# A change to a kernel

A Trainium2 kernel in Tile. Each change is traced through the code before it is run; then its result is given, and at the end why.

## The inputs

From the reference program:

~~~python
D_MODEL = 1024
BATCH = 1
SEQ = 512
DEPTH = 1
CTX_LEN = 256
GRID_W = 64
MIX_WIDTH = D_MODEL
FOURIER_WIDTH = MIX_WIDTH // 2
LRU_WIDTH = MIX_WIDTH // 2
FOURIER_HEADS = 8
FOURIER_HEAD_DIM = FOURIER_WIDTH // FOURIER_HEADS
LRU_HEADS = 8
LRU_HEAD_DIM = LRU_WIDTH // LRU_HEADS
IN_WIDTH = FOURIER_WIDTH + 2 * LRU_WIDTH
CONV_W = 4
LRU_C = 8.0
PEER_HEADS = 8
PEER_NKEYS = 128
PEER_EXPERTS = PEER_NKEYS * PEER_NKEYS
PEER_KEY_HALF = 128
PEER_TOPK = 16
PEER_CHUNK = 128
N_MOD = 6
EPS = 1e-6
kernel_name = 'hybrid_fnet_rglru_peer_block'
_drawn_inputs = setup_inputs
def setup_inputs(seed: int = 0) -> dict:
    key = jax.random.key(seed)
    ks = jax.random.split(key, 24)
    D = D_MODEL
    def nrm(k, shape, scale):
        return jax.random.normal(k, shape, jnp.float32) * scale
    u = jax.random.uniform(ks[14], (DEPTH, 2, LRU_WIDTH), jnp.float32, minval=0.9, maxval=0.999)
    a0 = u ** (1.0 / LRU_C)
    return {
        'x': nrm(ks[0], (BATCH, SEQ, D), 1.0),
        'c': nrm(ks[1], (BATCH, D), 1.0),
        'ctx': nrm(ks[2], (BATCH, CTX_LEN, D), 1.0),
        'c_ctx': nrm(ks[3], (D,), 1.0),
        'w_mod': nrm(ks[4], (DEPTH, D, N_MOD * D), 0.5 * D ** -0.5),
        'b_mod': nrm(ks[5], (DEPTH, N_MOD * D), 0.02),
        'norm1_g': 1.0 + nrm(ks[6], (DEPTH, D), 0.02),
        'w_in': nrm(ks[7], (DEPTH, D, IN_WIDTH), D ** -0.5),
        'conv_w': nrm(ks[8], (DEPTH, CONV_W, LRU_WIDTH), CONV_W ** -0.5),
        'conv_b': nrm(ks[9], (DEPTH, LRU_WIDTH), 0.02),
        'lru_w_a': nrm(ks[10], (DEPTH, 2, LRU_HEADS, LRU_HEAD_DIM, LRU_HEAD_DIM), LRU_HEAD_DIM ** -0.5),
        'lru_b_a': nrm(ks[11], (DEPTH, 2, LRU_WIDTH), 0.02),
        'lru_w_x': nrm(ks[12], (DEPTH, 2, LRU_HEADS, LRU_HEAD_DIM, LRU_HEAD_DIM), LRU_HEAD_DIM ** -0.5),
        'lru_b_x': nrm(ks[13], (DEPTH, 2, LRU_WIDTH), 0.02),
        'lru_lambda': jnp.log(a0) - jnp.log1p(-a0),
        'fourier_out_g': 1.0 + nrm(ks[15], (DEPTH, FOURIER_WIDTH), 0.02),
        'lru_out_g': 1.0 + nrm(ks[16], (DEPTH, LRU_WIDTH), 0.02),
        'w_out': nrm(ks[17], (DEPTH, MIX_WIDTH, D), MIX_WIDTH ** -0.5),
        'norm2_g': 1.0 + nrm(ks[18], (DEPTH, D), 0.02),
        'peer_w_q': nrm(ks[19], (DEPTH, D, PEER_HEADS * 2 * PEER_KEY_HALF), D ** -0.5),
        'peer_sub_keys': nrm(ks[20], (DEPTH, PEER_HEADS, 2, PEER_NKEYS, PEER_KEY_HALF), PEER_KEY_HALF ** -0.5),
        'peer_u': nrm(ks[21], (DEPTH, PEER_EXPERTS, D), D ** -0.5),
        'peer_v': nrm(ks[22], (DEPTH, PEER_EXPERTS, D), PEER_HEADS ** -0.5),
        'final_norm_g': 1.0 + nrm(ks[23], (D,), 0.02),
    }
def setup_inputs(seed=0):
    import zlib
    import numpy as np
    out = dict(_drawn_inputs(seed))
    spreads = {}
    factors = {'ctx': 3.404,
     'norm1_g': 7.05,
     'conv_b': 7.899,
     'lru_b_a': 27.992,
     'lru_b_x': 24.215,
     'fourier_out_g': 22.073,
     'lru_out_g': 53.708,
     'norm2_g': 28.134,
     'final_norm_g': 25.378}
    for name, (base, spread) in spreads.items():
        noise = np.random.default_rng([zlib.crc32(name.encode()), seed]).standard_normal(out[name].shape)
        drawn = base * np.exp(spread * noise) if base else spread * noise
        out[name] = __import__('jax').numpy.asarray(drawn.astype(out[name].dtype))
    for name, factor in factors.items():
        out[name] = (out[name] * factor).astype(out[name].dtype)
    return out
~~~

## The kernel

This version passes the check below. Parts that the changes do not touch are left out, as marked.

~~~python
from contextlib import ExitStack
import numpy as np
import concourse.bass as bass
import concourse.tile as tile
from concourse import mybir
F32 = mybir.dt.float32
F32R = mybir.dt.float32r
F16 = mybir.dt.float16
U32 = mybir.dt.uint32
I32 = mybir.dt.int32
AF = mybir.ActivationFunctionType
ALU = mybir.AluOpType
P = 128
T = 512
C = 256
L = C + T
ND = 8
NB = 4
# ... lines 19 to 22 left out
NCAND = 50
TC = 16
TG = 96
TD = T - TG
NCH = TD // TC
NSP = 4
NV0 = 2
JG = 8
NG = P // JG
V_BMOD, V_N1, V_N2, V_FN, V_CW, V_CB, V_BA, V_BX, V_LAM, V_FG, V_LG = (
    0, 48, 56, 64, 72, 88, 92, 100, 108, 116, 120)
NV = 124
NBUF = 35
NACT = 20
NW = 8
def build(tc, xT, ctxT, c2, c2t, vecs, wm, wsh_d, wu, wf, wg, wgate, wo, wq, keys, u, v, urow, vrow,
          dft, c64, alt, sel, eye, out, dbg=None):
    nc = tc.nc
    dbg = dbg or {}
    V, S, G, PE = nc.vector, nc.scalar, nc.gpsimd, nc.tensor
    es = ExitStack()
    cpool = es.enter_context(tc.tile_pool(name="const", bufs=1))
    xpool = es.enter_context(tc.tile_pool(name="xres", bufs=1))
    raws = es.enter_context(tc.tile_pool(name="raw", bufs=2))
    wspl = es.enter_context(tc.tile_pool(name="wsplit", bufs=2))
    psum = es.enter_context(tc.tile_pool(name="psum", bufs=1, space=bass.MemoryType.PSUM))
    dpool = es.enter_context(tc.tile_pool(name="dram", bufs=1, space=bass.MemoryType.DRAM))
    def act(o, i, f, bias=None, scale=None):
        kw = {}
        if bias is not None:
            kw["bias"] = bias
        if scale is not None:
            kw["scale"] = scale
        return S.activation(o, i, f, **kw)
    def after(ins, prev, why):
        if prev is not None:
            tc.add_manual_dep(ins, prev.name,
                              mybir.DependencyInfo(mybir.DependencyClass.NoSync,
                                                   mybir.DependencyReason.DATA), reason=why)
    last = [None]
    def traced():
        return nc.cur_bb.bb.instructions
    def in_order(first, engines):
        ins = traced()
        k = next(n for n in reversed(range(len(ins))) if ins[n] is first)
        prev = {}
        for i in list(ins[k:]):
# ... lines 70 to 75 stand in the diff
        last[0] = ins
    def pst(tag="ps", n=512, dt=F32):
        return psum.tile([P, n], dt, tag=tag, name="ps_" + tag, bufs={"ps": 5, "pm": 1, "pa": 2}[tag])
    def load(ap, st=""):
        t = raws.tile([P, 2048], F32, tag="raw" + st, name="raw")
        nc.sync.dma_start(t, ap)
        return t
    lo_ins = [None]
    def split(dst, src, lo_eng=None):
        act(dst[0], src, AF.Copy)
        lo_ins[0] = (lo_eng or V).tensor_tensor(dst[1], src, dst[0].bitcast(F32), op=ALU.subtract).ins
        return dst
    def split_w(raw, h, lo_eng=None, st=""):
        return split((wspl.tile([P, 1024], F32R, tag="whi" + st, name="whi"),
                      wspl.tile([P, 1024], F32R, tag="wlo" + st, name="wlo")),
                     raw[:, h * 1024:(h + 1) * 1024], lo_eng)
    def mm3(ps, a, b, start, stop):
        PE.matmul(ps, a[0], b[0], start=start, stop=False)
        PE.matmul(ps, a[0], b[1], start=False, stop=False)
        PE.matmul(ps, a[1], b[0], start=False, stop=stop)
    def cut(pair, sl):
        return pair[0][:, sl], pair[1][:, sl]
    vec = cpool.tile([P, NV], F32, name="vec")
    first_load = nc.sync.dma_start(vec, vecs).ins
    ones = cpool.tile([P, P], F32, name="ones")
    V.memset(ones, 1.0)
    epst = cpool.tile([P, 1], F32, name="epst")
    V.memset(epst, EPS)
    mods = cpool.tile([P, 48], F32, name="mods")
    modc = cpool.tile([P, 16], F32, name="modc")
    def rsqrt(r, m, ss, n):
        tact(r, ss, AF.Abs_reciprocal_sqrt, bias=epst, scale=1.0 / n)
        V.tensor_scalar(m, ss, 1.0 / n, EPS, op0=ALU.mult, op1=ALU.add)
        V.scalar_tensor_tensor(m, m, -0.5, r, op0=ALU.mult, op1=ALU.mult)
        V.tensor_tensor(m, m, r, op=ALU.mult)
        V.scalar_tensor_tensor(r, m, 1.5, r, op0=ALU.add, op1=ALU.mult)
    x2 = [xpool.tile([P, T], F32, name=f"x{d}") for d in range(ND)]
    p1 = ExitStack()
    bp = p1.enter_context(tc.tile_pool(name="b", bufs=NBUF))
    p1c = p1.enter_context(tc.tile_pool(name="p1c", bufs=1))
    def bt(dt=F32, n=L):
        return bp.tile([P, n], dt, tag="b", name="b")
    def bt2(n):
        return bt(F32R, n), bt(F32R, n)
    cc = cpool.tile([P, ND, 2], F32, name="cc")
    nc.sync.dma_start(cc, c2t)
    sil = [p1c.tile([P, 1024], F32, name="sil"), p1c.tile([P, 1024], F32, tag="t4k", name="t4k")]
    for z in range(2):
        nc.sync.dma_start(sil[z], bass.AP(tensor=c2.tensor, offset=c2.offset + z * 1024, ap=[[0, P], [1, 1024]]))
    i2 = cpool.tile([2, 2], F32, name="i2")
    nc.sync.dma_start(i2, eye[0:2, 0:2])
    xn = [bt() for d in range(ND)]
    wsc = {}
    def load_sc(w):
        if w < 2:
            t = load(wm[w], "U")
            wsc[2 * w], wsc[2 * w + 1] = t[:, :1024], t[:, 1024:]
        else:
            for b, tag in enumerate(("whiU", "wloU")):
# ... lines 135 to 159 stand in the diff
    for z in range(2):
        for q in range(2):
            sg = bt(F32, 512)
            o = sil[z][:, q * 512:(q + 1) * 512]
            tact(sg, o, AF.Sigmoid)
            V.tensor_tensor(o, o, sg, op=ALU.mult)
# ... lines 166 to 211 stand in the diff
    shv = shT.rearrange("p (d z) -> p z d", z=2)
    hx = []
    def shift_mm(n, ds):
        for d in ds:
            PE.matmul(shp[n][:2], cc[:, d, :], wsh[d, n], start=(d == 0), stop=(d == ND - 1))
        if d == ND - 1:
            act(shr[n][:2], shp[n][:2], AF.Copy)
    def shift_cols(n):
        for d in range(4 * n, 4 * n + 4):
            PE.matmul(shT[:, 2 * d:2 * d + 2], shr[n][:2, d % 4 * P:(d % 4 + 1) * P], i2, start=True, stop=True)
# ... lines 222 to 227 stand in the diff
        hx.append(split(bt2(L), xn[d]))
        if "hx" in dbg:
            nc.sync.dma_start(dbg["hx"][d], xn[d])
    pss0 = [(pst(), pst()) for h in range(2)]
    def u_mm(pss, wps, d):
        for h in range(2):
# ... lines 234 to 241 stand in the diff
    u_mm(pss0, wpu, 0)
    shift_mm(1, range(4, ND))
    u_mm(pss0, wpu, 1)
    shift_cols(1)
    for d in range(4, ND):
# ... lines 247 to 281 stand in the diff
        for j in range(4):
            cw = vec[:, V_CW + 4 * j + k:V_CW + 4 * j + k + 1]
            cb = vec[:, V_CB + k:V_CB + k + 1]
            if j == 0:
                V.tensor_scalar(yc, pc[:, 0:C], cw, cb, op0=ALU.mult, op1=ALU.add)
                V.tensor_scalar(yx, px[:, :, 0:64], cw, cb, op0=ALU.mult, op1=ALU.add)
            else:
                V.scalar_tensor_tensor(yc, pc[:, j:j + C], cw, yc, op0=ALU.mult, op1=ALU.add)
# ... lines 290 to 338 stand in the diff
                    V.tensor_tensor_scan(r, a, xi, 0.0, op0=ALU.mult, op1=ALU.add)
                    hsum.append(r)
# ... lines 341 to 409 stand in the diff
            ps = pst()
            for t4 in range(4):
                a = cut(fs[t4], slice(k * P, (k + 1) * P))
                mm3(ps[:, :256], a, cut(dsb[s], slice(t4 * 256, (t4 + 1) * 256)), t4 == 0, t4 == 3)
            if s == 0:
                for t4 in range(4):
                    a = cut(fs[t4], slice(k * P, (k + 1) * P))
# ... lines 417 to 424 stand in the diff
        act(bs, pB[:, :256], AF.Copy)
        Y = bt(F32, 512)
# ... lines 427 to 470 stand in the diff
            nc.sync.dma_start(out[d], x2[d])
        es.close()
        return
    hp = es.enter_context(tc.tile_pool(name="h2", bufs=1))
    ap_ = es.enter_context(tc.tile_pool(name="acts", bufs=3))
    pt0 = ExitStack()
    tp = pt0.enter_context(tc.tile_pool(name="tmp", bufs=4))
    A2 = hp.tile([P, ND], F32, name="A2")
    V.tensor_scalar(A2, mods[:, 32:40], 1.0, None, op0=ALU.add)
    V.tensor_tensor(A2, A2, vec[:, V_N2:V_N2 + 8], op=ALU.mult)
    eyeR = hp.tile([P, P], F32R, name="eyeR")
    G.dma_start(eyeR, eye)
    def tmp():
        return tp.tile([P, T], F32, tag="sq", name="sq")
    def rms1024(tmp, sl, n):
        ss = pst("pa")
        for d in range(ND):
            sq = tmp()
            act(sq[:, :n], x2[d][:, sl], AF.Square)
            PE.matmul(ss[:, :n], ones, sq[:, :n], start=(d == 0), stop=(d == ND - 1))
        r = tmp()
        m = tmp()
        rsqrt(r[:, :n], m[:, :n], ss[:, :n], 1024)
        return r[:, :n]
    r = rms1024(tmp, slice(0, T), T)
    h2 = []
    for d in range(ND):
        xn = tmp()
        V.tensor_tensor(xn, x2[d], r, op=ALU.mult)
        act(xn, xn, AF.Identity, bias=mods[:, 24 + d:25 + d], scale=A2[:, d:d + 1])
        h2.append(split((hp.tile([P, T], F32R, name=f"h2h{d}"), hp.tile([P, T], F32R, name=f"h2l{d}")), xn))
        if "h2" in dbg:
            nc.sync.dma_start(dbg["h2"][d], xn)
    pt0.close()
    gx = tc.tile_pool(name="gx", bufs=1)
    gxp = es.enter_context(gx)
    eidx = gxp.tile([P, P], I32, name="eidx")
    gw = gxp.tile([P, P], F32, name="gw")
    dots = gxp.tile([P, P], F32, name="dots")
    pt = ExitStack()
    tpool = pt.enter_context(tc.tile_pool(name="tok", bufs=1))
    pq = ExitStack()
    qp = pq.enter_context(tc.tile_pool(name="q", bufs=2))
    def transposed(n):
        return tpool.tile([P, T], F16, name=n)
    posT, i1T, i2T, ghT, glT = (transposed(n) for n in ("posT", "i1T", "i2T", "ghT", "glT"))
    M = qp.tile([P, 4, 2, 8, 16], F32, name="M", bufs=1)
    I = qp.tile([P, 4, 2, 8, 16], U32, name="I", bufs=1)
    SC = qp.tile([P, 4, 8, 16], F32, name="SC", bufs=1)
    PO = qp.tile([P, 4, 8, 16], U32, name="PO", bufs=1)
    def top16(src, n, vals, idx):
        V.max(vals[:, 0:8], src)
        V.max_index(idx[:, 0:8], vals[:, 0:8], src)
        rest = qp.tile([P, n], F32, tag=f"rest{n}", name="rest")
        V.match_replace(rest, vals[:, 0:8], src, -3.4e38)
        V.max(vals[:, 8:16], rest)
        V.max_index(idx[:, 8:16], vals[:, 8:16], rest)
    for h in range(8):
        raw = load(wq[h])
        kraw = qp.tile([P, 256], F32, tag="kraw", name="kraw")
        nc.sync.dma_start(kraw, keys[h])
        kp = split((qp.tile([P, 256], F32R, tag="khi", name="khi"),
                    qp.tile([P, 256], F32R, tag="klo", name="klo")), kraw, G)
        for p in range(2):
            wp = split_w(raw, p, G)
            ps = pst()
            for d in range(ND):
                mm3(ps, cut(wp, slice(d * P, (d + 1) * P)), h2[d], d == 0, d == ND - 1)
            qT = split((qp.tile([P, T], F32R, tag="qhi", name="qhi"),
                        qp.tile([P, T], F32R, tag="qlo", name="qlo")), ps)
            ps = pst()
            for t4 in range(4):
                sl = slice(t4 * P, (t4 + 1) * P)
                mm3(ps[:, sl], cut(qT, sl), cut(kp, slice(p * P, (p + 1) * P)), True, True)
            sc = qp.tile([P, T], F32, tag="sc", name="sc")
            act(sc, ps, AF.Copy)
            for t4 in range(4):
                top16(sc[:, t4 * P:(t4 + 1) * P], P, M[:, t4, p, h], I[:, t4, p, h])
# ... lines 549 to 551 left out
        for a in range(8):
            n = ROWLEN[a]
            V.tensor_tensor(cand[:, :, START[a]:START[a] + n], s2[:, :, 0:n],
                            s1[:, :, a:a + 1].to_broadcast([P, 4, n]), op=ALU.add)
        V.tensor_tensor(cand[:, :, 42:50], s1[:, :, 8:16], s2[:, :, 0:1].to_broadcast([P, 4, 8]), op=ALU.add)
        for t4 in range(4):
            top16(cand[:, t4], NCAND, SC[:, t4, h], PO[:, t4, h])
# ... lines 559 to 561 left out
    V.tensor_tensor(EX, SCv, SCv[:, :, 0:1].to_broadcast([P, 32, 16]), op=ALU.subtract)
    act(EX, EX, AF.Exp)
    V.tensor_reduce(Z, EX, axis=mybir.AxisListType.X, op=ALU.add)
    V.reciprocal(Z, Z)
# ... lines 566 to 570 left out
    V.tensor_tensor(GL, EXv, GH, op=ALU.subtract)
# ... lines 572 to 579 left out
    r1T = qp.tile([P, T], F16, name="r1T", bufs=1)
    r2T = qp.tile([P, T], F16, name="r2T", bufs=1)
    for dst, src in ((posT, lambda a: PH[:, a]), (r1T, lambda a: IH[:, a, 0]), (r2T, lambda a: IH[:, a, 1]),
                     (ghT, lambda a: GH[:, a]), (glT, lambda a: GL[:, a])):
        ps = pst()
        for a in range(4):
            PE.matmul(ps[:, a * P:(a + 1) * P], src(a), ident, start=True, stop=True)
        act(dst, ps, AF.Copy)
    def gather_idx(dst, rT, base, terms, cond, op):
        acc = pst("pm")
        n = len(terms)
        for k, (c, thr) in enumerate(terms):
            if c is None:
                PE.matmul(acc, selt[:, base + k], rT, start=(k == 0), stop=(k == n - 1))
                continue
            ps = pst()
            PE.matmul(ps, selt[:, base + k], rT, start=True, stop=True)
            t = qp.tile([P, T], F16, tag="lk", name="lk")
            V.scalar_tensor_tensor(t, cond, float(thr), ps, op0=op, op1=ALU.mult)
            PE.matmul(acc, ident, t, start=(k == 0), stop=(k == n - 1))
        act(dst, acc, AF.Copy)
    gather_idx(i1T, r1T, 0, [(None, 0)] + [(1, START[a]) for a in range(1, 16)], posT, ALU.is_ge)
    bT = qp.tile([P, T], F16, name="bT", bufs=1)
    V.tensor_scalar(bT, posT, 40.0, None, op0=ALU.subtract)
    V.scalar_tensor_tensor(bT, posT, 42.0, bT, op0=ALU.is_ge, op1=ALU.mult)
    V.tensor_tensor(bT, posT, bT, op=ALU.subtract)
    for a in range(1, 8):
        m = qp.tile([P, T], F16, tag="lk", name="lk")
        V.tensor_scalar(m, posT, float(START[a]), float(ROWLEN[a - 1]), op0=ALU.is_ge, op1=ALU.mult)
        V.tensor_tensor(bT, bT, m, op=ALU.subtract)
    gather_idx(i2T, r2T, 16, [(1, b) for b in range(16)], bT, ALU.is_equal)
    ps = pst()
    PE.matmul(ps[:, 0:P], i1T[:, 0:P], ident, start=True, stop=True)
    PE.matmul(ps[:, P:2 * P], i2T[:, 0:P], ident, start=True, stop=True)
    e2 = qp.tile([P, P], F32, name="e2", bufs=1)
    act(e2, ps[:, P:2 * P], AF.Copy)
    V.scalar_tensor_tensor(eidx, ps[:, 0:P], 128.0, e2, op0=ALU.mult, op1=ALU.add)
    pq.close()
    po = ExitStack()
    op_ = po.enter_context(tc.tile_pool(name="oh", bufs=2))
    iof = raws.tile([P, P, TC], F32, tag="raw", name="iof")
    G.iota(iof, pattern=[[1, P], [0, TC]], base=0, channel_multiplier=0, allow_small_or_imprecise_dtypes=True)
# ... lines 622 to 624 left out
    for ch in range(NCH):
        sl = slice(TG + ch * TC, TG + (ch + 1) * TC)
        def row(t):
            return t[:, sl][:, None, :].to_broadcast([P, P, TC])
        X0 = op_.tile([P, P, TC], F16, tag="X0", name="X0")
        Y0 = op_.tile([P, P, TC], F16, tag="Y0", name="Y0", bufs=1)
        Y1 = op_.tile([P, P, TC], F16, tag="Y1", name="Y1")
        Y2 = op_.tile([P, P, TC], F16, tag="Y2", name="Y2")
        V.tensor_tensor(X0, io, row(i1T), op=ALU.is_equal)
        V.tensor_tensor(Y0, io, row(i2T), op=ALU.is_equal)
        V.tensor_tensor(Y1, Y0, row(ghT), op=ALU.mult)
        V.tensor_tensor(Y2, Y0, row(glT), op=ALU.mult)
        stg = op_.tile([P, P, TC], F32, tag="stg", name="stg")
        for q in range(TC // 4):
            ps = pst()
            for t in range(4):
                o = ps[:, t * P:(t + 1) * P]
                PE.matmul(o, X0[:, :, 4 * q + t], Y1[:, :, 4 * q + t], start=True, stop=False)
                PE.matmul(o, X0[:, :, 4 * q + t], Y2[:, :, 4 * q + t], start=False, stop=True)
            act(stg[:, :, 4 * q:4 * q + 4], ps.rearrange("p (t j) -> p j t", t=4), AF.Copy, scale=1.0 / GSC)
# ... lines 645 to 647 left out
    def phase_a(g, lo_eng=None, extra=None):
        at = []
        for w in range(JG // 2):
            raw = load(u[g * (JG // 2) + w], "U")
            for h in range(2):
                wp = split_w(raw, h, lo_eng, "U")
                ps = pst("pa")
                for d in range(ND):
                    mm3(ps[:, :TD], cut(wp, slice(d * P, (d + 1) * P)), cut(h2[d], slice(TG, T)),
                        d == 0, d == ND - 1)
                if w % 2 == 0 and h == 0:
                    at.append(act_tile())
                act(at[-1][:, (2 * w + h) % 4], ps[:, :TD], AF.Gelu_apprx_tanh)
                if extra:
                    extra()
        return at
    Ad = dpool.tile([NSP, 2, P, JG // 2 * TD], F32, name="Ad")
    for g in range(NSP):
        for z, at in enumerate(phase_a(g, G)):
            nc.sync.dma_start(Ad[g, z], at.rearrange("p j t -> p (j t)"))
    po.close()
    pt.close()
    wpool = es.enter_context(tc.tile_pool(name="wts", bufs=NW))
    gpool = es.enter_context(tc.tile_pool(name="gts", bufs=2))
    rp = es.enter_context(tc.tile_pool(name="rows", bufs=3))
    def phase_v(g, at):
        gt = gpool.tile([P, NCH, JG, TC], F32, tag="gt", name="gt")
        nc.sync.dma_start(gt, Gd[g].rearrange("p c (j t) -> p c j t", j=JG))
        ws = []
        for j in range(JG):
            a = at[j // 4][:, j % 4]
            av = a.rearrange("p (c t) -> p c t", t=TC)
            V.tensor_tensor(av, av, gt[:, :, j], op=ALU.mult)
            ws.append(split((wpool.tile([P, TD], F32R, tag="wh", name="wh"),
                             wpool.tile([P, TD], F32R, tag="wl", name="wl")), a))
        for w in range(4):
            raw = load(v[4 * g + w])
            for h in range(2):
                d = 2 * w + h
                wp = split_w(raw, h)
                ps = pst()
                for j in range(JG):
                    mm3(ps[:, :TD], cut(wp, slice(j * P, (j + 1) * P)), ws[j], j == 0, j == JG - 1)
                xd = x2[d][:, TG:]
                V.scalar_tensor_tensor(xd, ps[:, :TD], mods[:, 40 + d:41 + d], xd, op0=ALU.mult, op1=ALU.add)
# ... lines 693 to 696 left out
    for z in range(2):
        ps = pst()
        for k in range(4):
            d = 4 * z + k
            o = ps[:, k * P:(k + 1) * P]
            PE.matmul(o, h2[d][0][:, 0:P], eyeR, start=True, stop=False)
            PE.matmul(o, h2[d][1][:, 0:P], eyeR, start=False, stop=True)
        act(hrow[:, z * 512:(z + 1) * 512], ps, AF.Copy)
# ... lines 705 to 707 left out
    def fetch(tab, s):
        t = rp.tile([P, 1024], F32, tag="row", name="row")
        G.indirect_dma_start(out=t[:TG], out_offset=None, in_=tab,
                                   in_offset=bass.IndirectOffsetOnAxis(ap=eidx[:TG, s:s + 1], axis=0))
        return t[:TG]
    def row_u(s):
        t = fetch(urow, s)
        ins = V.scalar_tensor_tensor(t, t, 1.0, hrow[:TG], op0=ALU.mult, op1=ALU.mult,
                                     accum_out=dots[:TG, s:s + 1])
        after(ins.ins, pace[0], "rows spread over the groups")
    def row_w(h):
        dv = dots[:TG, 16 * h:16 * h + 16]
        act(dv, dv, AF.Gelu_apprx_tanh)
        gv = gw[:TG, 16 * h:16 * h + 16]
        V.scalar_tensor_tensor(gv, gv, 1.0 / GSC, dv, op0=ALU.mult, op1=ALU.mult)
    def row_v(s):
        t = fetch(vrow, s)
        o = oacc[:TG]
        if s == 0:
            ins = V.tensor_scalar(o, t, gw[:TG, s:s + 1], None, op0=ALU.mult)
        else:
            ins = V.scalar_tensor_tensor(o, t, gw[:TG, s:s + 1], o, op0=ALU.mult, op1=ALU.add)
        after(ins.ins, pace[0], "rows spread over the groups")
# ... lines 731 to 738 left out
    def finish(sl, n):
        r = rms1024(tmp2, sl, n)
        for d in range(ND):
            o = tmp2()
            V.scalar_tensor_tensor(o[:, :n], x2[d][:, sl], vec[:, V_FN + d:V_FN + d + 1], r,
                                   op0=ALU.mult, op1=ALU.mult)
            nc.sync.dma_start(out[d][:, sl], o[:, :n])
    def rows_done():
        oh = rp.tile([P, 1024], F32R, tag="row", name="row")
        ol = rp.tile([P, 1024], F32R, tag="row", name="row")
        split((oh, ol), oacc)
        for d in range(ND):
            ps = pst()
            PE.matmul(ps[:, :TG], oh[:, d * P:(d + 1) * P], eyeR[:, :TG], start=True, stop=False)
            PE.matmul(ps[:, :TG], ol[:, d * P:(d + 1) * P], eyeR[:, :TG], start=False, stop=True)
            xd = x2[d][:, :TG]
            V.scalar_tensor_tensor(xd, ps[:, :TG], mods[:, 40 + d:41 + d], xd, op0=ALU.mult, op1=ALU.add)
        finish(slice(0, TG), TG)
# ... lines 757 to 769 left out
    for g in range(NSP):
        at = [act_tile() for z in range(2)]
        for z in range(2):
            nc.sync.dma_start(at[z].rearrange("p j t -> p (j t)"), Ad[g, z])
        if g == NSP - 1:
            pend = phase_a(NSP, None, some_rows)
        phase_v(g, at)
# ... lines 777 to 780 left out
    finish(slice(TG, T), TD)
# ... lines 782 to 787 left out
def hilo(c):
    hi = r12(c.astype(np.float32))
    return hi, r12((c - hi.astype(np.float64)).astype(np.float32))
def prep(i):
# ... lines 792 to 804 left out
    st = lambda m: m.reshape(ND, P, 2, 2, P).transpose(2, 1, 3, 0, 4).reshape(2, P, 2048)
# ... lines 806 to 808 left out
    gt = np.zeros((P, 2, 2, 2, 2, P), np.float32)
# ... lines 810 to 863 left out
~~~

## The check

Each version is built for the chip and then run in the instruction-level simulator with its race detector on. The run must end, and the outputs must be finite and agree with the reference within bounds. A version can fail by a data race, a semaphore race, a deadlock, NaN or inf, wrong values, a read of memory that it has not written, or a refusal by the build. The simulator fills memory that was never written with NaN and refuses most reads of bytes that still belong to an earlier tile. Tile gives a tile its slot at its first write; tiles of one tag take their slots in the order in which the code first writes them, while other ready work may be reordered; a deadlock over slots is found when the kernel is built. The race detector takes semaphore waits and drains, with what follows from them, as order. Queue order serves between TensorE's matmuls and transposes, except in the row-tile case below; on another engine it does not order a compute instruction's write after an earlier compute instruction's read, whatever the distance. It also counts as data races, when nothing orders them, two engines on one PSUM bank and 32-partition quadrant, reads included; two matmuls from different row tiles of one tiling mode into one bank and quadrant; and two Pool instructions in which different Q7 cores both read or both write the same 16 partitions, the cores being counted from each operand's start partition. A wait on an engine's compute instruction covers its earlier compute instructions. Most reads of SBUF or PSUM bytes last written under another tensor's name are refused, padding included.

## Change 1, to the kernel above

~~~diff
--- before.py
+++ after.py
@@ -70,6 +70,14 @@
             if i.engine in engines:
                 after(i, prev.get(i.engine), "program order")
                 prev[i.engine] = i
+        return ins[-1], prev
+    def hold_back(mark, engines):
+        at, prev = mark
+        ins = traced()
+        k = next(n for n in reversed(range(len(ins))) if ins[n] is at)
+        for i in list(ins[k + 1:]):
+            if i.engine in engines and i.engine in prev:
+                after(i, prev[i.engine], "program order")
     def tact(*a, **kw):
         ins = act(*a, **kw).ins
         after(ins, last[0], "activation table order")
@@ -135,25 +143,43 @@
                 t = wsc[2 * w + b] = wspl.tile([P, 1024], F32, tag=tag, name=tag)
                 nc.sync.dma_start(t, wm[w, :, b * 1024:(b + 1) * 1024])
     wsh = {}
-    def load_sh(n):
-        for d in range(ND):
+    def load_sh(n, ds):
+        for d in ds:
             wsh[d, n] = bt(F32, 512)
             nc.sync.dma_start(wsh[d, n], wsh_d[d, n])
     load_sc(0)
+    load_sc(1)
     for d in range(ND):
         nc.sync.dma_start(x2[d], xT[d])
-    load_sc(1)
+    load_sc(2)
+    load_sc(3)
+    load_sh(0, range(4))
     for d in range(ND):
         nc.sync.dma_start(xn[d][:, :C], ctxT[d])
-    load_sc(2)
-    load_sc(3)
+    load_sh(0, range(4, ND))
     rawu = {0: load(wu[0])}
-    load_sh(0)
-    load_sh(1)
+    load_sh(1, range(ND))
     rawu[1] = load(wu[1], "U")
     graw = load(wgate)
     in_order(first_load, (nc.sync.engine,))
     start = traced()[-1]
+    lam = vec[:, V_LAM:V_LAM + 8]
+    sp, e_, s_, q_, z8, n8 = (cpool.tile([P, 8], F32, name=n) for n in ("sp", "e_", "s_", "q_", "z8", "n8"))
+    tact(e_, lam, AF.Abs)
+    tact(e_, e_, AF.Exp, scale=-1.0)
+    V.tensor_scalar(s_, e_, 2.0, None, op0=ALU.add)
+    V.reciprocal(s_, s_)
+    V.tensor_tensor(s_, s_, e_, op=ALU.mult)
+    V.tensor_tensor(q_, s_, s_, op=ALU.mult)
+    V.memset(sp, 1.0 / 17)
+    for n in (15, 13, 11, 9, 7, 5, 3, 1):
+        V.tensor_tensor(sp, sp, q_, op=ALU.mult)
+        V.tensor_scalar(sp, sp, 1.0 / n, None, op0=ALU.add)
+    V.tensor_tensor(sp, sp, s_, op=ALU.mult)
+    V.tensor_scalar(e_, lam, -1.0, 0.0, op0=ALU.mult, op1=ALU.max)
+    V.scalar_tensor_tensor(sp, sp, 2.0, e_, op0=ALU.mult, op1=ALU.add)
+    V.tensor_scalar(z8, sp, 8.0, None, op0=ALU.mult)
+    V.tensor_scalar(n8, sp, -8.0, None, op0=ALU.mult)
     sg = cpool.tile([P, ND, 2], F32, name="sg")
     tact(sg, cc, AF.Sigmoid)
     V.tensor_tensor(cc, cc, sg, op=ALU.mult)
@@ -166,46 +192,12 @@
     def mod_dot(dst, wt, z):
         junk = p1c.tile([P, 1024], mybir.dt.bfloat16, tag="junk", name="junk")
         return V.scalar_tensor_tensor(junk, wt, 1.0, sil[z], op0=ALU.mult, op1=ALU.mult, accum_out=dst).ins
-    def mod_dot2(dst, wt):
-        pr = p1c.tile([P, 1024], F32, tag="t4k", name="t4k")
-        ins = G.tensor_tensor(pr, wt, sil[0], op=ALU.mult).ins
-        S.activation(pr, pr, AF.Copy, accum_out=dst)
-        return ins
     def mod_bias(a, b):
         V.tensor_tensor(mods[:, a:b], mods[:, a:b], vec[:, V_BMOD + a:V_BMOD + b], op=ALU.add)
     def sc_dots(w):
         for k in (2 * w, 2 * w + 1):
             for z, dst in enumerate((mods, modc)):
                 mod_dot(dst[:, 8 + k:9 + k], wsc[k], z)
-    sc_dots(0)
-    ssx = pst()
-    ssc = pst()
-    for d in range(ND):
-        sq = bt()
-        act(sq[:, C:], x2[d], AF.Square)
-        PE.matmul(ssx, ones, sq[:, C:], start=(d == 0), stop=(d == ND - 1))
-    for d in range(ND):
-        sq = bt()
-        act(sq[:, :C], xn[d][:, :C], AF.Square)
-        PE.matmul(ssc[:, :C], ones, sq[:, :C], start=(d == 0), stop=(d == ND - 1))
-    sc_dots(1)
-    sc_dots(2)
-    rstd = bt()
-    m = bt()
-    rsqrt(rstd[:, C:], m[:, C:], ssx, 1024)
-    rsqrt(rstd[:, :C], m[:, :C], ssc[:, :C], 1024)
-    def norm1(d, eng):
-        eng.tensor_tensor(xn[d][:, C:], x2[d], rstd[:, C:], op=ALU.mult)
-        eng.tensor_tensor(xn[d][:, :C], xn[d][:, :C], rstd[:, :C], op=ALU.mult)
-    for d in range(4):
-        norm1(d, V)
-        norm1(4 + d, G)
-    sc_dots(3)
-    A1 = cpool.tile([P, 2, ND], F32, name="A1")
-    for z, mm in enumerate((mods, modc)):
-        V.tensor_tensor(mm[:, 8:16], mm[:, 8:16], vec[:, V_BMOD + 8:V_BMOD + 16], op=ALU.add)
-        V.scalar_tensor_tensor(A1[:, z], mm[:, 8:16], 1.0, vec[:, V_N1:V_N1 + 8], op0=ALU.add, op1=ALU.mult)
-    wpu = [split_w(rawu[0], h) for h in range(2)]
     shp = [pst("pa"), pst("pa")]
     shr = [bt(F32, 512), bt(F32, 512)]
     shT = pst("pm", 16)
@@ -222,6 +214,40 @@
         sl = slice(4 * n, 4 * n + 4)
         for z, mm in enumerate((mods, modc)):
             V.tensor_tensor(mm[:, sl], shv[:, z, sl], vec[:, V_BMOD + 4 * n:V_BMOD + 4 * n + 4], op=ALU.add)
+    rstd = bt()
+    m = bt()
+    def mean_squares(src, sl, n):
+        ss = pst()
+        for d in range(ND):
+            sq = bt()
+            act(sq[:, :n], src[d], AF.Square)
+            PE.matmul(ss[:, :n], ones, sq[:, :n], start=(d == 0), stop=(d == ND - 1))
+        return ss[:, :n]
+    def norm1(eng, d, src, sl):
+        eng.tensor_tensor(xn[d][:, sl], src, rstd[:, sl], op=ALU.mult)
+    sx, sc = slice(C, L), slice(0, C)
+    sc_dots(0)
+    sc_dots(1)
+    ssx = mean_squares(x2, sx, T)
+    sc_dots(2)
+    rsqrt(rstd[:, sx], m[:, sx], ssx, 1024)
+    shift_mm(0, range(4))
+    for d in range(4):
+        norm1(V, d, x2[d], sx)
+        norm1(G, 4 + d, x2[4 + d], sx)
+    ssc = mean_squares([xn[d][:, sc] for d in range(ND)], sc, C)
+    shift_mm(0, range(4, ND))
+    sc_dots(3)
+    A1 = cpool.tile([P, 2, ND], F32, name="A1")
+    for z, mm in enumerate((mods, modc)):
+        V.tensor_tensor(mm[:, 8:16], mm[:, 8:16], vec[:, V_BMOD + 8:V_BMOD + 16], op=ALU.add)
+        V.scalar_tensor_tensor(A1[:, z], mm[:, 8:16], 1.0, vec[:, V_N1:V_N1 + 8], op0=ALU.add, op1=ALU.mult)
+    rsqrt(rstd[:, sc], m[:, sc], ssc, 1024)
+    for d in range(4):
+        norm1(V, d, xn[d][:, sc], sc)
+        norm1(G, 4 + d, xn[4 + d][:, sc], sc)
+    shift_cols(0)
+    wpu = [split_w(rawu[0], h, (V, G)[h]) for h in range(2)]
     def make_hx(d):
         act(xn[d][:, :C], xn[d][:, :C], AF.Identity, bias=modc[:, d:d + 1], scale=A1[:, 1, d:d + 1])
         act(xn[d][:, C:], xn[d][:, C:], AF.Identity, bias=mods[:, d:d + 1], scale=A1[:, 0, d:d + 1])
@@ -234,8 +260,6 @@
             a = cut(wps[h], slice(d * P, (d + 1) * P))
             mm3(pss[h][0][:, :C], a, cut(hx[d], slice(0, C)), d == 0, d == ND - 1)
             mm3(pss[h][1], a, cut(hx[d], slice(C, L)), d == 0, d == ND - 1)
-    shift_mm(0, range(ND))
-    shift_cols(0)
     shift_mm(1, range(4))
     for d in range(4):
         make_hx(d)
@@ -247,35 +271,22 @@
         make_hx(d)
     for d in range(2, ND):
         u_mm(pss0, wpu, d)
-    in_order(start, (PE.engine, S.engine, V.engine))
-    lam = vec[:, V_LAM:V_LAM + 8]
-    sp, e_, s_, q_, z8, n8 = (cpool.tile([P, 8], F32, name=n) for n in ("sp", "e_", "s_", "q_", "z8", "n8"))
-    act(e_, lam, AF.Abs)
-    tact(e_, e_, AF.Exp, scale=-1.0)
-    V.tensor_scalar(s_, e_, 2.0, None, op0=ALU.add)
-    V.reciprocal(s_, s_)
-    V.tensor_tensor(s_, s_, e_, op=ALU.mult)
-    V.tensor_tensor(q_, s_, s_, op=ALU.mult)
-    V.memset(sp, 1.0 / 17)
-    for n in (15, 13, 11, 9, 7, 5, 3, 1):
-        V.tensor_tensor(sp, sp, q_, op=ALU.mult)
-        V.tensor_scalar(sp, sp, 1.0 / n, None, op0=ALU.add)
-    V.tensor_tensor(sp, sp, s_, op=ALU.mult)
-    V.tensor_scalar(e_, lam, -1.0, 0.0, op0=ALU.mult, op1=ALU.max)
-    V.scalar_tensor_tensor(sp, sp, 2.0, e_, op0=ALU.mult, op1=ALU.add)
-    V.tensor_scalar(z8, sp, 8.0, None, op0=ALU.mult)
-    V.tensor_scalar(n8, sp, -8.0, None, op0=ALU.mult)
+    wpu1 = [split_w(rawu[1], h, V, "U") for h in range(2)]
+    opened = in_order(start, (PE.engine, S.engine, V.engine))
     pads = []
     for n in range(2):
         pad = p1c.tile([P, 259 + 8 * 67], F32, name=f"pad{n}")
         G.memset(pad, 0.0)
         pads.append(pad)
-    def conv(k, psc, psx):
+    def u_evac(k, psc, psx):
+        pad = pads[k % 2]
+        act(pad[:, 2:258], psc[:, :C], AF.Copy)
+        act(pad[:, 259:].rearrange("p (r w) -> p r w", r=8)[:, :, 2:66],
+            psx.rearrange("p (r w) -> p r w", r=8), AF.Copy)
+    def conv(k):
         pad = pads[k % 2]
         pc = pad[:, :259]
         px = pad[:, 259:].rearrange("p (r w) -> p r w", r=8)
-        act(pc[:, 2:258], psc[:, :C], AF.Copy)
-        act(px[:, :, 2:66], psx.rearrange("p (r w) -> p r w", r=8), AF.Copy)
         y = bt()
         yc = y[:, :C]
         yx = y[:, C:].rearrange("p (r w) -> p r w", r=8)
@@ -290,49 +301,48 @@
                 V.scalar_tensor_tensor(yx, px[:, :, j:j + 64], cw, yx, op0=ALU.mult, op1=ALU.add)
         if "y" in dbg:
             nc.sync.dma_start(dbg["y"][k], y)
-        return y
+        ys[k] = (y, bt2(L))
+    def y_split(k):
+        split(ys[k][1], ys[k][0])
     ys = {}
-    def u_out(w, pss):
-        for h in range(2):
-            y = conv(2 * w + h, *pss[h])
-            ys[2 * w + h] = (y, split(bt2(L), y))
     hsum = []
-    lru_end = [None]
-    def lru(w):
-        gp = split_w(graw, w)
-        rr, xx, aa = {}, {}, {}
-        for h in range(2):
-            k = 2 * w + h
-            y, yp = ys[k]
+    rr, xx = {}, {}
+    gp = {}
+    def gates(k):
+        w, h = k // 2, k % 2
+        y, yp = ys[k]
+        for dr in range(2):
+            gt = []
+            for g in range(2):
+                o = ((dr * 2 + g) * 2 + h) * P
+                a = cut(gp[w], slice(o, o + P))
+                psc = pst()
+                psx = pst()
+                mm3(psc[:, :C], a, cut(yp, slice(0, C)), True, True)
+                mm3(psx, a, cut(yp, slice(C, L)), True, True)
+                r = bt()
+                o = (V_BA if g == 0 else V_BX) + 4 * dr + k
+                tact(r[:, :C], psc[:, :C], AF.Sigmoid, bias=vec[:, o:o + 1])
+                tact(r[:, C:], psx, AF.Sigmoid, bias=vec[:, o:o + 1])
+                gt.append(r)
+            G.tensor_tensor(gt[1], gt[1], y, op=ALU.mult)
+            rr[k, dr], xx[k, dr] = gt
+    aa = {}
+    def decays(ks):
+        for k in ks:
             for dr in range(2):
-                gt = []
-                for g in range(2):
-                    o = ((dr * 2 + g) * 2 + h) * P
-                    a = cut(gp, slice(o, o + P))
-                    psc = pst()
-                    psx = pst()
-                    mm3(psc[:, :C], a, cut(yp, slice(0, C)), True, True)
-                    mm3(psx, a, cut(yp, slice(C, L)), True, True)
-                    r = bt()
-                    o = (V_BA if g == 0 else V_BX) + 4 * dr + k
-                    tact(r[:, :C], psc[:, :C], AF.Sigmoid, bias=vec[:, o:o + 1])
-                    tact(r[:, C:], psx, AF.Sigmoid, bias=vec[:, o:o + 1])
-                    gt.append(r)
-                G.tensor_tensor(gt[1], gt[1], y, op=ALU.mult)
-                rr[h, dr], xx[h, dr] = gt
-        for h in range(2):
-            for dr in range(2):
-                o = 4 * dr + 2 * w + h
-                r = rr[h, dr]
-                a = aa[h, dr] = bt()
+                o = 4 * dr + k
+                r = rr[k, dr]
+                a = aa[k, dr] = bt()
                 tact(a, r, AF.Exp, scale=n8[:, o:o + 1])
                 tact(r, r, AF.Tanh, scale=z8[:, o:o + 1])
                 a2 = bt()
                 G.tensor_tensor(a2, a, a, op=ALU.mult)
                 V.scalar_tensor_tensor(r, a2, 1.0, r, op0=ALU.add, op1=ALU.mult)
-        for h in range(2):
+    def scans(ks):
+        for k in ks:
             for dr in range(2):
-                r, xi, a = rr[h, dr], xx[h, dr], aa[h, dr]
+                r, xi, a = rr[k, dr], xx[k, dr], aa[k, dr]
                 tact(r, r, AF.Sqrt)
                 V.tensor_tensor(xi, xi, r, op=ALU.mult)
                 if dr == 0:
@@ -341,69 +351,116 @@
                 else:
                     V.tensor_tensor_scan(r[:, C - 1::-1], a[:, C - 1::-1], xi[:, C - 1::-1], 0.0,
                                          op0=ALU.mult, op1=ALU.add)
-                    lru_end[0] = V.tensor_tensor_scan(
-                        r[:, L - 1:C - 1:-1], a[:, L - 1:C - 1:-1], xi[:, L - 1:C - 1:-1],
-                        r[:, 0:1], op0=ALU.mult, op1=ALU.add).ins
+                    V.tensor_tensor_scan(r[:, L - 1:C - 1:-1], a[:, L - 1:C - 1:-1], xi[:, L - 1:C - 1:-1],
+                                         r[:, 0:1], op0=ALU.mult, op1=ALU.add)
                     G.tensor_tensor(hsum[-1][:, C:], hsum[-1][:, C:], r[:, C:], op=ALU.add)
-    def gate_branch(w):
-        raw = load(wg[w], "U")
-        for h in range(2):
-            wp = split_w(raw, h, V, "U")
-            ps = pst("pa")
-            for d in range(ND):
-                mm3(ps, cut(wp, slice(d * P, (d + 1) * P)), cut(hx[d], slice(C, L)), d == 0, d == ND - 1)
-            t = bt(F32, 512)
-            act(t, ps, AF.Copy)
-            gel.append(t)
-    gel = []
-    start = traced()[-1]
-    wpu1 = [split_w(rawu[1], h, V, "U") for h in range(2)]
-    u_out(0, pss0)
-    pss1 = [(pst(), pst()) for h in range(2)]
-    for d in range(ND):
-        u_mm(pss1, wpu1, d)
-    u_out(1, pss1)
-    lru(0)
-    gate_branch(0)
-    lru(1)
-    gate_branch(1)
-    in_order(start, (PE.engine,))
-    fps = [pst() for _ in range(4)]
-    for w in range(2):
-        raw = load(wf[w])
-        for h in range(2):
-            wp = split_w(raw, h, V)
-            for e in range(2):
-                d = 4 * w + 2 * h + e
-                b = cut(wp, slice(e * 512, (e + 1) * 512))
-                for t4 in range(4):
-                    mm3(fps[t4], cut(hx[d], slice(C + t4 * P, C + (t4 + 1) * P)), b, d == 0, d == ND - 1)
-    fs = [split(bt2(512), fps[t4]) for t4 in range(4)]
-    ssr = pst("pa")
-    for k in range(NB):
-        tact(gel[k], gel[k], AF.Gelu_apprx_tanh)
-        rx = hsum[k][:, C:]
-        V.tensor_tensor(rx, rx, gel[k], op=ALU.mult)
-        if "rx" in dbg:
-            nc.sync.dma_start(dbg["rx"][k], rx)
-        sq = bt(F32, 512)
-        act(sq, rx, AF.Square)
-        PE.matmul(ssr, ones, sq, start=(k == 0), stop=(k == NB - 1))
-    def norm_split(src, r, gcol):
-        V.scalar_tensor_tensor(src, src, vec[:, gcol:gcol + 1], r, op0=ALU.mult, op1=ALU.mult)
-        return split(bt2(512), src)
-    r = bt(F32, 512)
-    rsqrt(r, bt(F32, 512), ssr, 512)
-    mr = [norm_split(hsum[k][:, C:], r, V_LG + k) for k in range(NB)]
-    raw = load(dft)
-    dsb = [split_w(raw, s, G) for s in range(2)]
     c64_sb = p1c.tile([P, 2, 2, P], F32R, name="c64_sb")
     G.dma_start(c64_sb, c64)
     alt_sb = p1c.tile([P, 2], F32R, name="alt_sb")
     G.dma_start(alt_sb, alt)
+    gel = []
+    rawg = {}
+    wpg = {}
+    def gate_weights(k):
+        w, h = k // 2, k % 2
+        if h == 0:
+            rawg[0] = load(wg[w], "U")
+        wpg[k] = split_w(rawg[0], h, V, "U")
+    def gate_branch(k):
+        ps = pst("pa")
+        for d in range(ND):
+            mm3(ps, cut(wpg[k], slice(d * P, (d + 1) * P)), cut(hx[d], slice(C, L)), d == 0, d == ND - 1)
+        t = sil[1][:, k * 512:(k + 1) * 512] if k < 2 else bt(F32, 512)
+        act(t, ps, AF.Copy)
+        gel.append(t)
+    def u_block(k):
+        pss = (pst(), pst())
+        for d in range(ND):
+            a = cut(wpu1[k % 2], slice(d * P, (d + 1) * P))
+            mm3(pss[0][:, :C], a, cut(hx[d], slice(0, C)), d == 0, d == ND - 1)
+            mm3(pss[1], a, cut(hx[d], slice(C, L)), d == 0, d == ND - 1)
+        u_evac(k, *pss)
+    rawm = {}
+    def mod_col(k, st="U"):
+        w, b = k // 2, k % 2
+        if b == 0:
+            rawm[0] = load(wm[4 + w], st)
+        mod_dot(mods[:, 16 + k:17 + k], rawm[0][:, b * 1024:(b + 1) * 1024], 0)
+    def mod_cols(w, st=""):
+        mod_col(2 * w, st)
+        mod_col(2 * w + 1, st)
+    start = traced()[-1]
+    u_evac(0, *pss0[0])
+    u_evac(1, *pss0[1])
+    gp[0] = split_w(graw, 0)
+    conv(0)
+    y_split(0)
+    u_block(2)
+    gate_weights(0)
+    conv(1)
+    gates(0)
+    y_split(1)
+    conv(2)
+    mod_cols(0)
+    u_block(3)
+    gate_weights(1)
+    gates(1)
+    y_split(2)
+    conv(3)
+    mod_cols(1)
+    gate_branch(0)
+    gate_weights(2)
+    y_split(3)
+    decays([0, 1])
+    gate_branch(1)
+    gate_weights(3)
+    gp[1] = split_w(graw, 1)
+    scans([0, 1])
+    mod_cols(2)
+    gate_branch(2)
+    gates(2)
+    gates(3)
+    mod_cols(3)
+    fps = [pst() for _ in range(4)]
+    rawf = [load(wf[w]) for w in range(2)]
+    def f_weights(k):
+        return split_w(rawf[k // 2], k % 2)
+    def f_mm(k, wp):
+        for e in range(2):
+            d = 2 * k + e
+            b = cut(wp, slice(e * 512, (e + 1) * 512))
+            for t4 in range(4):
+                mm3(fps[t4], cut(hx[d], slice(C + t4 * P, C + (t4 + 1) * P)), b, d == 0, d == ND - 1)
+    f0 = f_weights(0)
+    f1 = f_weights(1)
+    mod_cols(4, "U")
+    mod_cols(5, "U")
+    decays([2])
+    gate_branch(3)
+    f_mm(0, f0)
+    f0 = f_weights(2)
+    decays([3])
+    f_mm(1, f1)
+    mod_cols(6, "U")
+    f1 = f_weights(3)
+    scans([2])
+    f_mm(2, f0)
+    f_mm(3, f1)
+    raw = load(dft, "U")
+    dsb = [split_w(raw, s, V, "U") for s in range(2)]
+    rawo = [load(wo[w]) for w in range(2)]
+    def out_weights(k):
+        wp = split_w(rawo[k // 2], k % 2, V, ("", "U")[k // 2 % 2])
+        if k % 2 and k < 4:
+            rawo.append(load(wo[2 + k // 2]))
+        return wp
+    fs = [split(bt2(512), fps[t4]) for t4 in range(4)]
+    scans([3])
+    wpo = {k: out_weights(k) for k in range(4)}
+    mod_bias(16, 24)
     Ys = []
     ssf = pst("pm")
-    for k in range(NB):
+    def dft_seq(k):
         ab = []
         for s in range(2):
             n = 258 - 2 * s
@@ -417,8 +474,10 @@
                     PE.matmul(ps[:, 256:258], a[0], alt_sb, start=(t4 == 0), stop=False)
                     PE.matmul(ps[:, 256:258], a[1], alt_sb, start=False, stop=(t4 == 3))
             ab.append(split(bt2(n), ps[:, :n]))
-        pA = pst()
-        pB = pst()
+        return ab
+    def dft_head(k, ab):
+        pA = pst("pa")
+        pB = pst("pa")
         mm3(pA[:, :258], (c64_sb[:, 0, 0], c64_sb[:, 0, 1]), ab[0], True, True)
         mm3(pB[:, :256], (c64_sb[:, 1, 0], c64_sb[:, 1, 1]), ab[1], True, True)
         bs = bt(F32, 256)
@@ -427,44 +486,88 @@
         act(Y[:, 256:257], pA[:, 256:257], AF.Copy)
         V.tensor_tensor(Y[:, 0:256], pA[:, 0:256], bs, op=ALU.subtract)
         V.tensor_tensor(Y[:, 511:256:-1], pA[:, 1:256], bs[:, 1:256], op=ALU.add)
-        sq = bt(F32, 512)
-        act(sq, Y, AF.Square)
-        PE.matmul(ssf, ones, sq, start=(k == 0), stop=(k == NB - 1))
-        Ys.append(Y)
         if "fm" in dbg:
             nc.sync.dma_start(dbg["fm"][k], Y)
-    for w in range(16):
-        t = load(wm[4 + w], "U")
-        for b in range(2):
-            k = 16 + 2 * w + b
-            wt = t[:, b * 1024:(b + 1) * 1024]
-            if w < 12:
-                after(mod_dot(mods[:, k:k + 1], wt, 0), lru_end[0], "order")
+        return Y
+    def scaled_split(src, col):
+        hi, lo = bt2(512)
+        act(hi, src, AF.Copy, scale=col)
+        V.scalar_tensor_tensor(lo, src, col, hi.bitcast(F32), op0=ALU.mult, op1=ALU.subtract)
+        return hi, lo
+    def dft_out(k, Y):
+        Ys.append(scaled_split(Y, vec[:, V_FG + k:V_FG + k + 1]))
+    def dft_sum(k, Y):
+        act(Y, Y, AF.Square)
+        PE.matmul(ssf, ones, Y, start=(k == 0), stop=(k == NB - 1))
+    def rec_out(k):
+        rx = hsum[k][:, C:]
+        V.tensor_tensor(rx, rx, gel[k], op=ALU.mult)
+        if "rx" in dbg:
+            nc.sync.dma_start(dbg["rx"][k], rx)
+        sq = bt(F32, 512)
+        act(sq, rx, AF.Square)
+        PE.matmul(ssr, ones, sq, start=(k == 0), stop=(k == NB - 1))
+    for k in range(NB):
+        tact(gel[k], gel[k], AF.Gelu_apprx_tanh)
+    ab0 = dft_seq(0)
+    ab1 = dft_seq(1)
+    ssr = pst("ps")
+    for k in range(NB):
+        rec_out(k)
+    Y0 = dft_head(0, ab0)
+    mod_col(14)
+    ab0 = dft_seq(2)
+    mod_col(15)
+    Y1 = dft_head(1, ab1)
+    dft_out(0, Y0)
+    ab1 = dft_seq(3)
+    mod_col(16)
+    Y2 = dft_head(2, ab0)
+    dft_out(1, Y1)
+    mod_col(17)
+    Y3 = dft_head(3, ab1)
+    dft_out(2, Y2)
+    dft_sum(0, Y0)
+    dft_out(3, Y3)
+    dft_sum(1, Y1)
+    dft_sum(2, Y2)
+    dft_sum(3, Y3)
+    r = bt(F32, 512)
+    rsqrt(r, bt(F32, 512), ssr, 512)
+    rF = bt(F32, 512)
+    rsqrt(rF, bt(F32, 512), ssf, 512)
+    mr = []
+    def rec_norm(k):
+        rx = hsum[k][:, C:]
+        G.tensor_tensor(rx, rx, r, op=ALU.mult)
+        mr.append(scaled_split(rx, vec[:, V_LG + k:V_LG + k + 1]))
+    def out_proj(k, wp, ms, r=None):
+        for e in range(2):
+            d = 2 * (k % 4) + e
+            ps = pst("ps")
+            for c in range(NB):
+                o = (e * 4 + c) * P
+                mm3(ps, cut(wp, slice(o, o + P)), ms[c], c == 0, c == NB - 1)
+            if r is None:
+                V.scalar_tensor_tensor(x2[d], ps, mods[:, 16 + d:17 + d], x2[d], op0=ALU.mult, op1=ALU.add)
             else:
-                mod_dot2(mods[:, k:k + 1], wt)
-        if w == 3:
-            mod_bias(16, 24)
+                t = bt(F32, 512)
+                V.scalar_tensor_tensor(t, ps, mods[:, 16 + d:17 + d], r, op0=ALU.mult, op1=ALU.mult)
+                G.tensor_tensor(x2[d], x2[d], t, op=ALU.add)
+    for k in range(8):
+        out_proj(k, wpo[k], *((Ys, rF) if k < 4 else (mr,)))
+        if k + 4 < 8:
+            wpo[k + 4] = out_weights(k + 4)
+        if k < 4:
+            rec_norm(k)
+        if k < 7:
+            mod_cols(9 + k, "U")
     mod_bias(24, 48)
-    def out_proj(half, ms):
-        for w in range(2):
-            raw = load(wo[2 * half + w])
-            for h in range(2):
-                wp = split_w(raw, h, G)
-                for e in range(2):
-                    d = 4 * w + 2 * h + e
-                    ps = pst("pa")
-                    for k in range(NB):
-                        o = (e * 4 + k) * P
-                        mm3(ps, cut(wp, slice(o, o + P)), ms[k], k == 0, k == NB - 1)
-                    V.scalar_tensor_tensor(x2[d], ps, mods[:, 16 + d:17 + d], x2[d],
-                                           op0=ALU.mult, op1=ALU.add)
-    out_proj(1, mr)
-    r = bt(F32, 512)
-    rsqrt(r, bt(F32, 512), ssf, 512)
-    out_proj(0, [norm_split(Ys[k], r, V_FG + k) for k in range(NB)])
+    in_order(start, (PE.engine, S.engine, V.engine))
     if "x2" in dbg:
         for d in range(ND):
             nc.sync.dma_start(dbg["x2"][d], x2[d])
+    hold_back(opened, (S.engine, V.engine, PE.engine))
     p1.close()
     if "stop1" in dbg:
         for d in range(ND):
~~~

### Trace

1. The diff, hunk by hunk.
- `in_order` now returns `ins[-1], prev`; new `hold_back` adds NoSync edges from the opening's last instruction per engine.
- Loads reordered: `load_sc(0..3)`, `load_sh` in ranges; tags rawU, whiU, wloU, raw, b.
- The lambda series (`sp`, `z8`, `n8`) moves to the start.
- `mod_dot2` removed; its use of the t4k tile goes.
- Norm 1 is split into `mean_squares` and `norm1` by slice; ps, b, pa, pm.
- `wpu1` moves before the opening's `in_order`.
- `conv`, `gates`, `decays`, `scans`, `gate_branch`, `u_block`, `mod_cols` are interleaved by hand.
- `dsb` moves to tag whiU/wloU; `out_weights` alternates "" and "U".
- `dft_seq`, `dft_head`, `dft_out`, `dft_sum`, `rec_norm`, `out_proj` are restructured.
- One `in_order(start, (PE.engine, S.engine, V.engine))` now closes the whole second section, then `hold_back`.

2. What order do the edges impose? `for i in list(ins[k:])` with `after(i, prev.get(i.engine), "program order")` chains every listed-engine instruction to its predecessor. From `start = traced()[-1]` before `u_evac(0, ...)` until after `mod_bias(24, 48)`, PE, S and V each run exactly in code order. Sync and GpSimd remain free. So any slot wait by an S instruction blocks all later S instructions, and each tag must be able to proceed in code order.

3. Opening, tag rawU (2 slots): wm0, wm1, then `rawu[1] = load(wu[1], "U")` takes wm0's slot, free after `sc_dots(0)`. The vector code reaches that before anything needs wu1. Tag whiU (2): w=2 and w=3 of `load_sc`, free after `sc_dots(2)` and `sc_dots(3)`; `wpu1` is written after both. That closes.

4. Opening, tag ps (5): ssx is read by the first `rsqrt`, ssc by the second; `pss0` takes four. pa holds the two shp tiles, pm holds shT. Even if nothing were released early, `rsqrt` of both precedes `u_mm(pss0, ...)` in the code. No wait runs backwards here.

5. Is `sil[1]` reused too early? `t = sil[1][:, k * 512:(k + 1) * 512] if k < 2` is written by S in `gate_branch`. The last reader is `sc_dots(3)` with z=1; all `mod_col` calls pass z=0. The same tile name is kept, so Tile tracks the write after read. That is closed.

6. Tag raw (2): wu0, graw, then wm4 by `mod_cols(0)` in wu0's place, and wm5 in wm4's place once its dots are done. graw stays until `gp[1] = split_w(graw, 1)`, before `mod_cols(2)`. Slots come from a free pool, so one circulating slot suffices for wm4 and wm5. wm6, wm7, wf0, wf1, wo0, wo1 follow as their predecessors' readers finish; wf0's last reader is `f_weights(1)`, wf1's `f_weights(3)`, both before `out_weights(0)`.

7. Tag whi (2): wpu[0], wpu[1], then gp[0] and gp[1], after `u_mm` ended on PE. `f0 = f_weights(0)` takes gp[0]'s slot (last read by `gates(1)`), `f1` takes gp[1]'s (last read by `gates(3)`). `f_weights(2)` follows `f_mm(0)`, `f_weights(3)` follows `f_mm(1)`. `out_weights(0)` and `(1)` follow `f_mm(2)` and `f_mm(3)`. All go forward.

8. Tag whiU/wloU (2 each), middle part. wpu1[0] and wpu1[1] hold both. `u_block(2)` reads `wpu1[0]`, then `gate_weights(0)` writes; `u_block(3)` reads `wpu1[1]`, then `gate_weights(1)`; `gate_branch(0)` then `gate_weights(2)`; `gate_branch(1)` then `gate_weights(3)`. wpg[2] ends with `gate_branch(2)`, wpg[3] with `gate_branch(3)`. Both slots are then free.

9. Tag whiU/wloU, last part. `dsb = [split_w(raw, s, V, "U") for s in range(2)]` writes two whiU and two wloU tiles: dsb[0] and dsb[1] fill both slots. Their readers are in `dft_seq`: `mm3(ps[:, :256], a, cut(dsb[s], slice(t4 * 256, (t4 + 1) * 256)), ...)`, called for k = 0, 1, 2, 3. Both tiles are therefore live until the PE ends `dft_seq(3)`.

10. Which tag does each `out_weights` use? `("", "U")[k // 2 % 2]`: k=0 gives 0, k=1 gives 0, k=2 gives 1, k=3 gives 1, k=4 and 5 give 0, k=6 and 7 give 1. `wpo = {k: out_weights(k) for k in range(4)}` stands before `def dft_seq`, and before every call of it. So `out_weights(2)` asks for a third whiU tile while dsb[0] and dsb[1] are live.

11. Can another instruction go first and free the slot? The first write of the new whiU tile is `act(dst[0], src, AF.Copy)`, on S, inside the ordered section. It needs dsb[0] or dsb[1] released, so `dft_seq(3)`'s matmuls (s=0 for dsb[0], s=1 for dsb[1]). On PE those follow `dft_head(0, ab0)`, whose `mm3(pA[:, :258], ..., ab[0], True, True)` reads ab0. ab0 comes from `ab.append(split(bt2(n), ps[:, :n]))`, whose high half is an S activation. That activation follows `out_weights(2)`'s activation on S by the chain of step 2.

The cycle is: S `out_weights(2)` waits for the release of dsb; the release waits for PE `dft_seq(3)`; that follows PE `dft_head(0)`; that reads S's split of `dft_seq(0)`; that follows S `out_weights(2)`.

12. Is there an escape? `wspl` is opened with `bufs=2` and `split_w` passes no other count. The two tags whi and whiU do not share slots. The left-out lines inside `dft_seq` cannot remove the printed read of dsb. GpSimd does not take part, as `out_weights` passes V. Without the manual edges S could evacuate the DFT first; with them it cannot.

13. Remaining places. `out_weights(4)` writes whi after `out_proj(0, wpo[0], ...)`; `out_weights(6)` after `out_proj(2, ...)`: forward. ps: fps's four tiles are freed by the `fs` splits, before `dft_seq`. `scaled_split` has one PSUM or SBUF input and an SBUF column, legal on V; `dft_head` gives V one PSUM input each time. GpSimd's `rec_norm` touches SBUF only. The b total over 35 slots is not counted here and is not needed.

14. Forecast: the slot cycle of step 11 is certain on every schedule, since it rests on ordering edges and a count of two. It is met when the kernel is built, before any value is computed. The build is expected to find a deadlock over the whiU slots.

Verdict before the run: it deadlocks (chance of passing: 4 in 100).

### Result

The version deadlocked.

~~~text
DeadlockException: Deadlock detected!
Tile raw_1655 (needed by I-1656, InstDMACopy from kernel.py::89) is waiting for a slot of tag 'rawU' of pool 'raw' (bufs=2); all of that tag's slots are held by raw_1438, raw_1546.
Tile whi_1307 (needed by I-1309, InstActivation from kernel.py::56) is waiting for a slot of tag 'whiU' of pool 'wsplit' (bufs=2); all of that tag's slots are held by whi_1261, whi_1265.
Tile raw_1315 (needed by I-1316, InstDMACopy from kernel.py::89) is waiting for a slot of tag 'raw' (without tag= or offset=, a tile's tag is its name) of pool 'raw' (bufs=2); all of that tag's slots are held by raw_1271, raw_1305.
If the tiles on a line above must be live at the same time, raise bufs= for their tag or give some of them another tag.
  line 963, in kernel: with _tile.TileContext(nc) as tc:
~~~

## Trying a fix

Step 11 found this fault: `whi_1307` is the high half of `out_weights(2)`, and `whi_1261` and `whi_1265`, which hold 'whiU', are those of `dsb`. The waits of `raw_1315` and `raw_1655` follow from it. The "U" splits must come after `dft_seq(3)`.

~~~diff
--- before.py
+++ after.py
@@ -457,5 +457,5 @@
     fs = [split(bt2(512), fps[t4]) for t4 in range(4)]
     scans([3])
-    wpo = {k: out_weights(k) for k in range(4)}
+    wpo = {k: out_weights(k) for k in range(2)}
     mod_bias(16, 24)
     Ys = []
@@ -522,4 +522,6 @@
     dft_out(0, Y0)
     ab1 = dft_seq(3)
+    for k in (2, 3):
+        wpo[k] = out_weights(k)
     mod_col(16)
     Y2 = dft_head(2, ab0)
~~~

The last readers of `dsb` now precede the two "U" splits on every ordered engine, so the scalar engine waits only for earlier code. `wo[3]` is still loaded after `wo[2]`. In the rest, tag "b" stays well under 35, since the 16 `hx` tiles are free by then, and `ssr` leaves four "ps" slots. The risk is a race or wrong value in the rewritten tail, which no run has yet reached. Chance of passing: 83 in 100.

The patched version passed the check.

The run confirms the cure for the check: the deadlock is gone, and no race or wrong value showed in the tail; it was not run on a chip. The cause says that the "U" splits "must come after `dft_seq(3)`". That is stricter than the rule. With the two shared slots kept, the splits may stand anywhere, provided that nothing which the matmuls of `dft_seq(3)` wait for follows them on an ordered engine. Two more slots, or another tag with room for both, could also break the cycle, if the space allows. Given up is the start of these two splits, and of the `wo[3]` load, ahead of the `dft_seq` calls; `dft_head(2, ab0)` and `dft_head(3, ab1)` still come after them in the code. The two hunks were run only together.

## Why change 1 failed

The rule is in the message and the code: a tag with `bufs=2` must get a slot back before its third tile is written, and under `in_order` that release may not need a later instruction of the engine that waits. Before the change `dsb` was split with `split_w(raw, s, G)`, without "U". Each `wo` split stood in `out_proj`, after every DFT matmul, and S and V were not chained there.

On a chip. The build stops while the instructions are being ordered, so no program exists and nothing reaches a chip.

The trace in hindsight. The forecast was right, and by the real cause. Steps 9 to 11 decided it, and they hold. Recounted: the tag sequence by k is "", "", "U", "U", "", "", "U", "U", as step 10 has it, and PE runs seq 0, seq 1, head 0, seq 2, head 1, seq 3, as step 11 needs. The trace did not foretell the waits on raw and rawU; they went with the cycle in the patched version. Step 13's forward order for `out_weights(4)` and `out_weights(6)` is borne out, since the patched version keeps it. Step 12 speaks of left-out lines inside `dft_seq`, but all its lines are printed, in the kernel or in the diff, so its conclusion stands. Step 13 gives `scaled_split` one tensor input that may be in PSUM; its V instruction reads two SBUF tensors, `src` and `hi`, besides the column, which is harmless here.

To carry over. When a change pins engines to code order and moves a prefetch earlier, count the live tiles of its tag at that point, and check that the last readers of the holders do not come after the prefetch through those same ordered engines.
